# Feed-forward gate/up weight sums: SBUF-sourced accumulate DMAs in place of repeated DRAM loads, with the ACT, DVE and Pool schedules reordered

A Trainium2 kernel in raw Bass, reviewed for correctness before it was run.

## The reference

~~~python
import jax, jax.numpy as jnp
from jax import lax
import numpy as np
D_MODEL = 1024
BATCH = 1
SEQ = 512
DEPTH = 1
DEC_BATCH = 1
DEC_SEQ = 32
PAST_LEN = 256
CHUNK = 64
EPS = 1e-6
NEG = -1e30
N_HEADS_A = 16
N_KV_A = 4
GROUP_A = N_HEADS_A // N_KV_A
HEAD_DIM_A = D_MODEL // N_HEADS_A
WINDOW = 128
WIN_CHUNKS = WINDOW // CHUNK
BAND = (WIN_CHUNKS + 1) * CHUNK
N_HEADS_B = 4
DV_B = D_MODEL // N_HEADS_B
DK_B = DV_B // 2
GATE_RANK = 16
GATE_TAU = 16.0
GLA_BLOCK = 16
D_FF = (((8 * D_MODEL + 2) // 3 + 255) // 256) * 256
WA_Q = N_HEADS_A * HEAD_DIM_A
WA_KV = N_KV_A * HEAD_DIM_A
WB_K = N_HEADS_B * DK_B
WB_V = N_HEADS_B * DV_B
SPLIT_SIZES = (WA_Q, WA_KV, WA_KV, WB_K, WB_K, WB_V, WB_V, GATE_RANK, D_MODEL, D_MODEL)
SPLIT_POINTS = tuple(int(v) for v in np.cumsum(SPLIT_SIZES)[:-1])
P_IN = int(sum(SPLIT_SIZES))
kernel_name = "hybrid_swa_sink_gla_stream_step"
def _rmsnorm(x, g):
    xf = x.astype(jnp.float32)
    y = xf * lax.rsqrt(jnp.mean(xf * xf, axis=-1, keepdims=True) + EPS)
    return (y * g.astype(jnp.float32)).astype(x.dtype)
def _alibi_slopes():
    return 2.0 ** (-8.0 * jnp.arange(1, N_HEADS_A + 1, dtype=jnp.float32) / N_HEADS_A)
def _alibi_band_bias(qpos, kpos):
    qc = qpos // CHUNK
    kc = kpos // CHUNK
    ok = ((kpos[:, None, :] >= 0) & (kc[:, None, :] <= qc[:, :, None])
          & (kc[:, None, :] >= qc[:, :, None] - WIN_CHUNKS))
    dist = jnp.abs(qpos[:, :, None] - kpos[:, None, :]).astype(jnp.float32)
    slopes = _alibi_slopes().reshape(N_KV_A, GROUP_A)
    bias = -slopes[None, :, :, None, None] * dist[:, None, None]
    return jnp.where(ok[:, None, None], bias, NEG)
def _band(x):
    B, T = x.shape[:2]
    nC = T // CHUNK
    xp = jnp.pad(x, ((0, 0), (WINDOW, 0), (0, 0), (0, 0)))
    xc = xp.reshape(B, nC + WIN_CHUNKS, CHUNK, *x.shape[2:])
    return jnp.concatenate([xc[:, j:j + nC] for j in range(WIN_CHUNKS + 1)], axis=2)
def _sink_attend(q, k, v, bias, sinks):
    s = jnp.einsum('bnqhgd,bnkhd->bnhgqk', q, k).astype(jnp.float32) * (HEAD_DIM_A ** -0.5) + bias
    sink = sinks.astype(jnp.float32).reshape(N_KV_A, GROUP_A)[None, None, :, :, None, None]
    m = jnp.maximum(jnp.max(s, axis=-1, keepdims=True), sink)
    p = jnp.exp(s - m)
    p = p / (jnp.sum(p, axis=-1, keepdims=True) + jnp.exp(sink - m))
    return jnp.einsum('bnhgqk,bnkhd->bnqhgd', p.astype(v.dtype), v)
def _gla(q, k, v, log_a, s0):
    B, T = q.shape[:2]
    nb = -(-T // GLA_BLOCK)
    pad = nb * GLA_BLOCK - T
    padf = lambda a: jnp.pad(a, ((0, 0), (0, pad), (0, 0), (0, 0)))
    blk = lambda a: padf(a).reshape(B, nb, GLA_BLOCK, *a.shape[2:]).astype(jnp.float32)
    qb, kb, vb, gb = blk(q), blk(k), blk(v), blk(log_a)
    cum = jnp.cumsum(gb, axis=2)
    last = cum[:, :, -1:]
    q_in = qb * jnp.exp(cum)
    k_in = kb * jnp.exp(-cum)
    k_out = kb * jnp.exp(last - cum)
    causal = jnp.tril(jnp.ones((GLA_BLOCK, GLA_BLOCK), jnp.float32))
    att = jnp.einsum('bnthd,bnshd->bnhts', q_in, k_in) * causal
    o_intra = jnp.einsum('bnhts,bnshv->bnthv', att, vb)
    dec = jnp.exp(last[:, :, 0])
    def step(S, xs):
        q_i, k_o, v_i, d_i = xs
        o = jnp.einsum('bthd,bhdv->bthv', q_i, S)
        S = S * d_i[..., None] + jnp.einsum('bshd,bshv->bhdv', k_o, v_i)
        return S, o
    xs = (jnp.moveaxis(q_in, 1, 0), jnp.moveaxis(k_out, 1, 0), jnp.moveaxis(vb, 1, 0), jnp.moveaxis(dec, 1, 0))
    S_T, o_inter = lax.scan(step, s0.astype(jnp.float32), xs)
    o = o_intra + jnp.moveaxis(o_inter, 0, 1)
    o = o.reshape(B, nb * GLA_BLOCK, *o.shape[3:])[:, :T]
    return o.astype(v.dtype), S_T
def _mix_projections(h, w_in, w_a2, b_a, g_q, g_k):
    B, T, _ = h.shape
    qa, ka, va, qb, kb, vb, rb, a1, ga, gb = jnp.split(h @ w_in, SPLIT_POINTS, axis=-1)
    qa = _rmsnorm(qa.reshape(B, T, N_HEADS_A, HEAD_DIM_A), g_q)
    ka = _rmsnorm(ka.reshape(B, T, N_KV_A, HEAD_DIM_A), g_k)
    va = va.reshape(B, T, N_KV_A, HEAD_DIM_A)
    qb = qb.reshape(B, T, N_HEADS_B, DK_B) * (DK_B ** -0.5)
    kb = kb.reshape(B, T, N_HEADS_B, DK_B)
    vb = vb.reshape(B, T, N_HEADS_B, DV_B)
    z = (a1 @ w_a2 + b_a).astype(jnp.float32)
    log_a = (jax.nn.log_sigmoid(z) / GATE_TAU).reshape(B, T, N_HEADS_B, DK_B)
    return qa, ka, va, qb, kb, vb, log_a, rb, ga, gb
def _merge(x, oa, ob, rb, ga, gb, g_ob, w_out):
    B, T, _ = x.shape
    ob = _rmsnorm(ob, g_ob).reshape(B, T, D_MODEL) * jax.nn.silu(rb)
    m = jax.nn.sigmoid(ga) * oa + jax.nn.sigmoid(gb) * ob
    return x + m @ w_out
def _ffn(x, g, w_gate, w_up, w_down):
    h = _rmsnorm(x, g)
    return x + (jax.nn.silu(h @ w_gate) * (h @ w_up)) @ w_down
def setup_inputs(seed: int = 0) -> dict:
    key = jax.random.key(seed)
    ks = jax.random.split(key, 20)
    nrm = lambda k, shape, s: jax.random.normal(k, shape, jnp.float32) * s
    L = min(WINDOW, PAST_LEN)
    return {
        "x_prompt": nrm(ks[0], (BATCH, SEQ, D_MODEL), 1.0),
        "x_sample": nrm(ks[1], (DEC_BATCH, DEC_SEQ, D_MODEL), 1.0),
        "cache_swa_k": nrm(ks[2], (DEPTH, DEC_BATCH, L, N_KV_A, HEAD_DIM_A), 1.0),
        "cache_swa_v": nrm(ks[3], (DEPTH, DEC_BATCH, L, N_KV_A, HEAD_DIM_A), 1.0),
        "state_gla": nrm(ks[4], (DEPTH, DEC_BATCH, N_HEADS_B, DK_B, DV_B), 0.5),
        "w_in": nrm(ks[5], (DEPTH, D_MODEL, P_IN), D_MODEL ** -0.5),
        "w_a2": nrm(ks[6], (DEPTH, GATE_RANK, WB_K), GATE_RANK ** -0.5),
        "b_a": nrm(ks[7], (DEPTH, WB_K), 0.1),
        "g_q": 1.0 + nrm(ks[8], (DEPTH, HEAD_DIM_A), 0.02),
        "g_k": 1.0 + nrm(ks[9], (DEPTH, HEAD_DIM_A), 0.02),
        "sinks": nrm(ks[10], (DEPTH, N_HEADS_A), 0.5),
        "g_ob": 1.0 + nrm(ks[11], (DEPTH, DV_B), 0.02),
        "w_out": nrm(ks[12], (DEPTH, D_MODEL, D_MODEL), D_MODEL ** -0.5),
        "g_mix": 1.0 + nrm(ks[13], (DEPTH, D_MODEL), 0.02),
        "g_ffn": 1.0 + nrm(ks[14], (DEPTH, D_MODEL), 0.02),
        "w_gate": nrm(ks[15], (DEPTH, D_MODEL, D_FF), D_MODEL ** -0.5),
        "w_up": nrm(ks[16], (DEPTH, D_MODEL, D_FF), D_MODEL ** -0.5),
        "w_down": nrm(ks[17], (DEPTH, D_FF, D_MODEL), D_FF ** -0.5),
    }
def reference(x_prompt, x_sample, cache_swa_k, cache_swa_v, state_gla, w_in, w_a2, b_a,
              g_q, g_k, sinks, g_ob, w_out, g_mix, g_ffn, w_gate, w_up, w_down):
    B, T, _ = x_prompt.shape
    nC = T // CHUNK
    qpos_p = jnp.arange(T, dtype=jnp.int32).reshape(nC, CHUNK)
    kpos_p = (jnp.arange(nC, dtype=jnp.int32)[:, None] * CHUNK - WINDOW
              + jnp.arange(BAND, dtype=jnp.int32)[None, :])
    bias_p = _alibi_band_bias(qpos_p, kpos_p)
    x = x_prompt
    pk, pv, ps = [], [], []
    for l in range(DEPTH):
        h = _rmsnorm(x, g_mix[l])
        qa, ka, va, qb, kb, vb, log_a, rb, ga, gb = _mix_projections(h, w_in[l], w_a2[l], b_a[l], g_q[l], g_k[l])
        oa = _sink_attend(qa.reshape(B, nC, CHUNK, N_KV_A, GROUP_A, HEAD_DIM_A),
                          _band(ka), _band(va), bias_p, sinks[l]).reshape(B, T, D_MODEL)
        ob, s_new = _gla(qb, kb, vb, log_a, jnp.zeros((B, N_HEADS_B, DK_B, DV_B), jnp.float32))
        x = _merge(x, oa, ob, rb, ga, gb, g_ob[l], w_out[l])
        x = _ffn(x, g_ffn[l], w_gate[l], w_up[l], w_down[l])
        pk.append(ka[:, T - WINDOW:])
        pv.append(va[:, T - WINDOW:])
        ps.append(s_new)
    y_prompt = x
    Bd, Tq, _ = x_sample.shape
    L = cache_swa_k.shape[2]
    qpos_s = (PAST_LEN + jnp.arange(Tq, dtype=jnp.int32))[None]
    kpos_s = (PAST_LEN - L + jnp.arange(L + Tq, dtype=jnp.int32))[None]
    bias_s = _alibi_band_bias(qpos_s, kpos_s)
    x = x_sample
    sk, sv, ss = [], [], []
    for l in range(DEPTH):
        h = _rmsnorm(x, g_mix[l])
        qa, ka, va, qb, kb, vb, log_a, rb, ga, gb = _mix_projections(h, w_in[l], w_a2[l], b_a[l], g_q[l], g_k[l])
        k_all = jnp.concatenate([cache_swa_k[l].astype(ka.dtype), ka], axis=1)[:, None]
        v_all = jnp.concatenate([cache_swa_v[l].astype(va.dtype), va], axis=1)[:, None]
        oa = _sink_attend(qa.reshape(Bd, 1, Tq, N_KV_A, GROUP_A, HEAD_DIM_A),
                          k_all, v_all, bias_s, sinks[l]).reshape(Bd, Tq, D_MODEL)
        ob, s_new = _gla(qb, kb, vb, log_a, state_gla[l])
        x = _merge(x, oa, ob, rb, ga, gb, g_ob[l], w_out[l])
        x = _ffn(x, g_ffn[l], w_gate[l], w_up[l], w_down[l])
        sk.append(ka)
        sv.append(va)
        ss.append(s_new)
    y_sample = x
    return (y_prompt, y_sample, jnp.stack(pk), jnp.stack(pv), jnp.stack(ps),
            jnp.stack(sk), jnp.stack(sv), jnp.stack(ss))
_drawn_inputs = setup_inputs
def setup_inputs(seed=0):
    import zlib
    import numpy as np
    out = dict(_drawn_inputs(seed))
    spreads = {}
    factors = {'g_q': 40.533, 'sinks': 200.0, 'g_ob': 8.0, 'g_ffn': 4.048}
    for name, (base, spread) in spreads.items():
        noise = np.random.default_rng([zlib.crc32(name.encode()), seed]).standard_normal(out[name].shape)
        drawn = base * np.exp(spread * noise) if base else spread * noise
        out[name] = __import__('jax').numpy.asarray(drawn.astype(out[name].dtype))
    for name, factor in factors.items():
        out[name] = (out[name] * factor).astype(out[name].dtype)
    return out
~~~

## The kernel before

This version passed the check below.

Parts that the change does not touch are left out, as marked.

~~~python
from contextlib import ExitStack
import numpy as np
import concourse.bass as bass
from concourse import mybir
F32 = mybir.dt.float32
F32R = mybir.dt.float32r
ALU = mybir.AluOpType
ACT = mybir.ActivationFunctionType
P = 128
D = 1024
SEQ = 512
DEC = 32
T = SEQ + DEC
TH = T // 2
KC = D // P
EPS = 1e-6
NEG = -1e30
HEADS_A, KV_A, HD = 16, 4, 64
CHUNK, WINDOW = 64, 128
HEADS_B, DK, DV = 4, 128, 256
RANK = 16
TAU = 16.0
O_QA, O_KA, O_VA = 0, 1024, 1280
O_QB, O_KB, O_VB, O_RB = 1536, 2048, 2560, 3584
O_A1, O_GA, O_GB = 4608, 4624, 5648
RING = 4
LN_EXP, EXP_TANH = "natural_log_exp_and_others", "exp_and_others"
TOK = [(j * P, P) for j in range(SEQ // P)] + [(SEQ, DEC)]
NJ = len(TOK)
SJ = NJ - 1
ROWS_ACT, ROWS_DVE = (0, 2, 4), (1, 3)
SCALE_ACT, SCALE_DVE = (0, 2), (1, 3, 4)
# ... lines 33 to 44 left out
IN_TILES = input_tiles()
N_IN = len(IN_TILES)
TILE_OF = {(kind, i): n for n, (kind, i, _) in enumerate(IN_TILES)}
OUT0 = N_IN
FF_GROUPS = [8, 8, 6]
# ... lines 50 to 55 left out
N_TILES = _n
N_SMALL = 7
USES = [2 if kind in ("vB", "vA", "kA", "qA") else 1 for kind, _, _ in IN_TILES]
USES += [1] * (N_TILES - N_IN)
PAIRS = [(g, GU0[g] + 2 * i) for g, m in enumerate(FF_GROUPS) for i in range(m)]
FIRST = [sum(FF_GROUPS[:g]) for g in range(len(FF_GROUPS))]
PAIR_OF = {}
# ... lines 63 to 65 left out
HK = KC // 2
POST_TILES = [n for n in range(N_IN) if USES[n] == 2]
# ... lines 68 to 71 left out
GH = HEADS_A // KV_A
UNITS = [(g, j) for g in range(KV_A) for j in range(NJ)]
NU = len(UNITS)
NB = 2
LAG = 2
UNIT0 = TILE_OF["ga", 1]
EARLY = 2
SOON = 5
KEYS_OUT = TILE_OF["qA", 2]
# ... lines 81 to 84 left out
GLA_INPUTS = [4 * h + (4 if h else 3) for h in range(HEADS_B)]
GLA_FINISH = [n + (2 if h == HEADS_B - 1 else 1) for h, n in enumerate(GLA_INPUTS)]
# ... lines 87 to 93 left out
NORMS = norm_order()
# ... lines 95 to 99 left out
def mixer_program(nc, x_prompt, x_sample, cache_k, cache_v, state, w_in, w_a2, b_a, g_q, g_k, sinks,
                  g_ob, w_out, g_mix, g_ffn, w_gate, w_up, w_down,
                  y_prompt, y_sample, nk_p, nv_p, ns_p, nk_s, nv_s, ns_s):
    with ExitStack() as ctx:
        def sem(name):
            return ctx.enter_context(nc.semaphore(name))
        def tensor(where, name, shape, dt=F32):
            return where.enter_context(nc.sbuf_tensor(name, shape, dt))
# ... lines 108 to 124 left out
        G_MIX, G_FFN, B_A, G_OB, G_Q, G_K = 0, 8, 16, 20, 22, 23
# ... lines 126 to 145 left out
        CB = tensor(gla, "CB", [P, HEADS_B, NJ, P + 1])
# ... lines 147 to 149 left out
        S = tensor(gla, "S", [P, 3, DV])
# ... lines 151 to 217 left out
        G = [ctx.enter_context(nc.psum_tensor(f"G{s}", [P, 2 * 512], F32)) for s in range(2)]
        X = [ctx.enter_context(nc.psum_tensor(f"X{s}", [P, 2 * 512], F32)) for s in range(2)]
        XB = [X[b // 2][:, 512 * (b % 2):512 * (b % 2) + 512] for b in range(4)]
        TURNED = [X[0], X[1], G[1]]
        BANKS = [[G[1][:, 0:TH], G[1][:, 512:512 + TH], G[0][:, 0:TH], G[0][:, 512:512 + TH]],
# ... lines 223 to 285 left out
        gb_used = sem("gb_used")
        m_ok = sem("m_ok")
        m_hi_ok = sem("m_hi_ok")
        m_lo_ok = sem("m_lo_ok")
        xt_done = sem("xt_done")
        xt_ok = sem("xt_ok")
        x2_sq = sem("x2_sq")
        x2_sum = sem("x2_sum")
        x2_ssq = sem("x2_ssq")
        f_in = sem("f_in")
        f_hi_ok = sem("f_hi_ok")
        f_ok = sem("f_ok")
        in_xcol = [sem("in_xcol0"), sem("in_xcol1")]
        fin_ok = sem("fin_ok")
        x_added = sem("x_added")
        in_s1 = [sem("in_s1_0"), sem("in_s1_1")]
        s1_ok = [sem("s1_ok0"), sem("s1_ok1")]
        s2_ok = [sem("s2_ok0"), sem("s2_ok1")]
        s3_ok = [sem("s3_ok0"), sem("s3_ok1")]
        s4_ok = sem("s4_ok")
        neg_ok = sem("neg_ok")
        neg4_ok = sem("neg4_ok")
        pair_hi = sem("pair_hi")
        pair_lo = sem("pair_lo")
        c4_hi_ok = sem("c4_hi_ok")
        c4_lo_ok = sem("c4_lo_ok")
        prod_done = sem("prod_done")
        p1_ok = sem("p1_ok")
        evicted = sem("evicted")
        gate_ok = sem("gate_ok")
        silu_ok = sem("silu_ok")
# ... lines 317 to 321 left out
        y_out = [sem("y_out0"), sem("y_out1")]
        def raw_free(eng, n):
            before = n - RING
            if before in PAIR_OF:
                q = PAIR_OF[before]
                eng.wait_ge(pair_lo, 3 * q + (1 if PAIRS[q][1] == before else 2))
                if PAIRS[q][1] == before:
                    eng.wait_ge(neg4_ok, q + 1)
            else:
# ... lines 331 to 333 left out
        def _(sp):
            def load_rows(js):
                for j in js:
                    t0, nt = TOK[j]
                    src = x_sample[0] if j == SJ else x_prompt[0, t0:t0 + nt, :]
                    sp.dma_start(xtok[0:nt, j, :], src).then_inc(in_x[j], 16)
            def twice(g):
                return g.unsqueeze(1).broadcast_to([1, 2, HD])
            load_rows(range(NJ))
            for dst, src in [
                    (prow[G_MIX:G_MIX + 8, :], g_mix[0].rearrange("(r n) -> r n", n=P)),
                    (prow[G_FFN:G_FFN + 8, :], g_ffn[0].rearrange("(r n) -> r n", n=P)),
# ... lines 346 to 349 left out
                    (srow[:, :], sinks)]:
                sp.dma_start(dst, src).then_inc(in_small, 16)
            for n, (_kind, _i, runs) in enumerate(IN_TILES):
                if n == 1:
                    sp.wait_ge(in_small, 16 * N_SMALL)
                    sp.wait_ge(in_x[SJ], 16)
                if n >= RING:
                    raw_free(sp, n)
                at = 0
                for col, width in runs:
                    src = w_in[0, :, col:col + width].rearrange("(k p) n -> p k n", p=P)
                    sp.dma_start(wraw[:, n % RING, :, at:at + width], src).then_inc(
                        wload[n % RING], 32 // len(runs))
                    at += width
                if n == RING - 1:
                    for dst, src in [(wa2[:, :], w_a2[0]),
                                     (kc_tok[:, :], cache_k[0, 0].rearrange("t h d -> t (h d)")),
                                     (vc[:, :], cache_v[0, 0].rearrange("t h d -> t (h d)")),
                                     (Sin[:, :, :], state[0, 0].rearrange("h k v -> k h v"))]:
                        sp.dma_start(dst, src).then_inc(in_caches, 16)
            def weights(n, w, row0, kc, col):
                raw_free(sp, n)
                src = w[0, row0:row0 + kc * P, col:col + P].rearrange("(k p) n -> p k n", p=P)
                sp.dma_start(wraw[:, n % RING, 0:kc, :], src).then_inc(wload[n % RING], 32)
            def up_weights(q, n, col):
                raw_free(sp, n)
                src = w_up[0, :, col:col + P].rearrange("(k p) n -> p k n", p=P)
                sp.dma_start(wraw[:, n % RING, HK:KC, :], src[:, HK:KC, :]).then_inc(wload[n % RING], 32)
                if q >= 2:
                    sp.wait_ge(pair_lo, 3 * (q - 1))
                sp.dma_start(csum[q % 2][:, 0], src[:, 0:HK, :]).then_inc(in_s1[q % 2], 16)
            def residual(i):
                if i >= 2:
                    sp.wait_ge(xt_done, i - 1)
                c = slice(i * P, (i + 1) * P)
                sp.dma_start(xcol[:, i % 2, 0:SJ, :], x_prompt[0, :, c].rearrange("(j p) n -> p j n", p=P))\
                    .then_inc(in_xcol[i % 2], 16)
                sp.dma_start(xcol[0:DEC, i % 2, SJ, :], x_sample[0, :, c]).then_inc(in_xcol[i % 2], 16)
            for i in range(RING):
                weights(OUT0 + i, w_out, 0, KC, i * P)
            sp.wait_ge(gb_used, KC)
            sp.wait_ge(qk_done, NU)
            residual(0)
            residual(1)
            for i in range(RING, KC):
                weights(OUT0 + i, w_out, 0, KC, i * P)
                residual(i - 2)
            for g, m in enumerate(FF_GROUPS):
                for i in range(m):
                    c = (FIRST[g] + i) * P
                    weights(GU0[g] + 2 * i, w_gate, 0, KC, c)
                    up_weights(FIRST[g] + i, GU0[g] + 2 * i + 1, c)
                    if g == 0 and i < 2:
                        residual(KC - 2 + i)
                for i in range(KC):
                    weights(DN0[g] + i, w_down, FIRST[g] * P, m, i * P)
        @block.gpsimd
        def _(pool):
            pool.memset(ident[:, :], 0.0).then_inc(pool_step, 1)
            pool.memset(cmask[:, :], 1.0).then_inc(pool_step, 1)
            pool.wait_ge(pool_step, 2)
            pool.affine_select(out=ident[:, :], in_=ident[:, :], compare_op=ALU.not_equal, fill=1.0,
                               base=0, pattern=[[-1, P]], channel_multiplier=1).then_inc(const_pool, 1)
            pool.iota(dist[:, :], pattern=[[-1, 2 * P]], base=P, channel_multiplier=1,
                      allow_small_or_imprecise_dtypes=True).then_inc(const_pool, 1)
            pool.affine_select(out=cmask[:, :], in_=cmask[:, :], compare_op=ALU.is_ge, fill=0.0,
                               base=0, pattern=[[1, P]], channel_multiplier=-1).then_inc(pool_step, 1)
            pool.wait_ge(pool_step, 3)
            cm = cmask[:, :].rearrange("p (b n) -> p b n", b=4)
            pool.affine_select(out=cm, in_=cm, compare_op=ALU.is_ge, fill=0.0, base=0,
                               pattern=[[-32, 4], [0, 32]], channel_multiplier=1).then_inc(const_pool, 1)
            def low_part(slot):
                pool.tensor_tensor(w_lo[:, slot, :, :], wraw[:, slot, :, :],
                                   w_hi[:, slot, :, :].bitcast(F32), ALU.subtract).then_inc(w_split, 1)
            def add_up(dst, q, half, done):
                g, _ = PAIRS[q]
                src = w_up[0, half * HK * P:(half + 1) * HK * P, q * P:(q + 1) * P]
                pool.dma_start(dst, src.rearrange("(k p) n -> p k n", p=P), accum_op=ALU.add).then_inc(done, 16)
            def first_sums(q):
                _, n = PAIRS[q]
                pool.wait_ge(in_s1[q % 2], 16 * (q // 2 + 1))
                add_up(csum[q % 2][:, 0], q, 1, s1_ok[q % 2])
                pool.wait_ge(neg_ok, 2 * q + 1)
                add_up(wraw[:, (n + 1) % RING, 0:HK, :], q, 0, s3_ok[q % 2])
                pool.wait_ge(neg_ok, 2 * q + 2)
                pool.wait_ge(s1_ok[q % 2], 16 * (q // 2 + 1))
                pool.dma_start(csum[q % 2][:, 1], csum[q % 2][:, 0], accum_op=ALU.add).then_inc(s2_ok[q % 2], 16)
            def last_sum(q):
                pool.wait_ge(neg4_ok, q + 1)
                pool.wait_ge(s2_ok[q % 2], 16 * (q // 2 + 1))
                pool.dma_start(csum4[:, :, :], csum[q % 2][:, 1], accum_op=ALU.add).then_inc(s4_ok, 16)
            def lows(ns):
                for n in ns:
                    pool.wait_ge(hi_done, gemms(n + 1))
                    low_part(n % RING)
            lows(range(GU0[0]))
            for g, m in enumerate(FF_GROUPS):
                q0 = FIRST[g]
                first_sums(q0)
                last_sum(q0)
                first_sums(q0 + 1)
                for q in range(q0, q0 + m):
                    if q + 1 < q0 + m:
                        last_sum(q + 1)
                    if q + 2 < q0 + m:
                        first_sums(q + 2)
                lows(range(DN0[g], DN0[g] + KC))
        @block.tensor
        def _(pe):
            def chunk(slot, ps, kc, last, b_hi, b_lo):
                for b in range(2):
                    cols = slice(b * TH, (b + 1) * TH)
                    o = ps[:, 512 * b:512 * b + TH]
                    pe.matmul(o, w_hi[:, slot, kc, :], b_hi[:, kc, cols], start=(kc == 0), stop=False)
                    pe.matmul(o, w_hi[:, slot, kc, :], b_lo[:, kc, cols], start=False, stop=False)
                    mm = pe.matmul(o, w_lo[:, slot, kc, :], b_hi[:, kc, cols], start=False, stop=(kc == last))
                return mm
            pe.wait_ge(const_pool, 1)
            pe.wait_ge(const_dve, 1)
            pe.wait_ge(in_small, 16 * N_SMALL)
            pe.transpose(G[0][:, 0:24], prow[:, :], ident[0:24, 0:24])
# ... lines 471 to 701 left out
            def gate_up(q):
# ... lines 703 to 713 left out
                elif q == FIRST[g]:
                    for r in range(2):
                        pe.wait_ge(set_free[(n + r) % 2], uses_before(n + r))
                pe.wait_ge(pair_lo, 3 * q + 1)
                product(b1, w_hi[:, r0, k1], w_lo[:, r0, k1], fa_hi[:, :, 0], fa_lo[:, :, 0],
                        ready=now(0))
                pe.wait_ge(pair_lo, 3 * q + 3)
                product(b5, c_hi[s][:, 0], c_lo[s][:, 0], fa_hi[:, :, 1], fa_lo[:, :, 1])
                if q == 0:
# ... lines 723 to 742 left out
            for g, m in enumerate(FF_GROUPS):
                for q in range(FIRST[g], FIRST[g] + m):
                    gate_up(q)
                for i in range(KC):
                    n = DN0[g] + i
                    pe.wait_ge(w_split, gemms(n + 1))
                    pe.wait_ge(set_free[n % 2], uses_before(n))
                    if i < 2:
                        pe.wait_ge(evicted, 6 * (FIRST[g] + m - 1))
                    for kc in range(m):
                        if i == 0:
                            pe.wait_ge(mid_ok, FIRST[g] + kc + 1)
                        mm = chunk(n % RING, G[n % 2], kc, m - 1, h_hi, h_lo)
                    mm.then_inc(gemm_done, 1)
                    if g == len(FF_GROUPS) - 1:
                        if i == 0:
                            pe.wait_ge(evicted, 6 * len(PAIRS))
                        if i >= 1:
                            turn_rows(i - 1)
            turn_rows(KC - 1)
        @block.scalar
        def _(act):
            steps = [0]
            def link(ins):
                steps[0] += 1
                ins.then_inc(act_step, 1)
                act.wait_ge(act_step, steps[0])
            def high_part(n):
                act.wait_ge(wload[n % RING], 32 * (n // RING + 1))
                before = n - RING
                if before in PAIR_OF:
                    act.wait_ge(prod_done, 7 * (PAIR_OF[before] + 1))
                elif before >= 0:
                    act.wait_ge(gemm_done, gemms(before + 1))
                act.activation(w_hi[:, n % RING, :, :], wraw[:, n % RING, :, :], ACT.Copy)\
                    .then_inc(pair_hi if n in PAIR_OF else hi_done, 1)
            def negatives(q):
                _, n = PAIRS[q]
                act.wait_ge(wload[n % RING], 32 * (n // RING + 1))
                raw_free(act, n + 1)
                act.activation(wraw[:, (n + 1) % RING, 0:HK, :], wraw[:, n % RING, 0:HK, :], ACT.Copy, scale=-1.0)\
                    .then_inc(neg_ok, 1)
                if q >= 2:
                    act.wait_ge(pair_lo, 3 * (q - 1))
                act.activation(csum[q % 2][:, 1], wraw[:, n % RING, 0:HK, :], ACT.Copy, scale=-1.0)\
                    .then_inc(neg_ok, 1)
            def last_negative(q):
                _, n = PAIRS[q]
                if q >= 1:
                    act.wait_ge(c4_lo_ok, q)
                act.activation(csum4[:, :, :], wraw[:, n % RING, HK:KC, :], ACT.Copy, scale=-1.0)\
                    .then_inc(neg4_ok, 1)
            def up_high_part(q):
                act.wait_ge(s3_ok[q % 2], 16 * (q // 2 + 1))
                high_part(PAIRS[q][1] + 1)
            def sums_high_part(q):
                act.wait_ge(s2_ok[q % 2], 16 * (q // 2 + 1))
                if q >= 2:
                    act.wait_ge(prod_done, 7 * (q - 1))
                act.activation(c_hi[q % 2][:, :], csum[q % 2][:, :], ACT.Copy).then_inc(pair_hi, 1)
            def last_sum_high_part(q):
                act.wait_ge(s4_ok, 16 * (q + 1))
                if q >= 1:
                    act.wait_ge(prod_done, 7 * q)
                act.activation(c4_hi[:, :, :], csum4[:, :, :], ACT.Copy).then_inc(c4_hi_ok, 1)
            act.preload_act_table_set(LN_EXP)
            act.wait_ge(const_dve, 3)
# ... lines 810 to 817 left out
            act.wait_ge(x_sums, len(ROWS_DVE))
            link(act.activation(rs[:, 0:NJ], rv[:, 0:NJ], ACT.Ln, scale=1.0 / D, bias=eps[:, :]))
            act.activation(rt[:, 0:NJ], rs[:, 0:NJ], ACT.Exp, scale=-0.5).then_inc(r_ok, 1)
            high_part(0)
            act.wait_ge(x_root, 1)
# ... lines 823 to 828 left out
            for c in range(KC):
# ... lines 830 to 832 left out
                act.activation(h_hi[:, c, :], TURNED[c % 3][:, 0:T], ACT.Copy,
                               scale=param[:, G_MIX + c:G_MIX + c + 1]).then_inc(h_hi_ok, 1)
            high_part(3)
            def gate_logs(h):
# ... lines 837 to 846 left out
            def gla_exps(h, part):
                if part == 0:
                    if h >= 2:
                        act.wait_ge(gla_state, h - 1)
                    act.wait_ge(cum_ok, HEADS_B)
                    act.activation(dec[:, h % 2, :], CB[:, h, :, P], ACT.Exp, scale=1.0 / TAU).then_inc(e_ok, 1)
                    act.wait_ge(d_ok, 5 * h + 1)
                    act.activation(tB[:, 0:T], tA[:, 0:T], ACT.Exp, scale=1.0 / TAU).then_inc(e_ok, 1)
                    act.activation(tC[:, 0:T], tA[:, 0:T], ACT.Exp, scale=-1.0 / TAU).then_inc(e_ok, 1)
                elif part == 1:
                    act.wait_ge(d_ok, 5 * h + 2)
                    act.activation(tB[:, 0:SEQ], tA[:, 0:SEQ], ACT.Exp, scale=1.0 / TAU).then_inc(e_ok, 1)
                    act.wait_ge(d_ok, 5 * h + 3)
                    act.activation(tC[:, 0:SEQ], tA[:, 0:SEQ], ACT.Exp, scale=1.0 / TAU).then_inc(e_ok, 1)
                else:
                    act.wait_ge(d_ok, 5 * h + 4)
                    act.activation(tB[:, 0:T], tA[:, 0:T], ACT.Exp, scale=1.0 / TAU).then_inc(e_ok, 1)
                    act.wait_ge(d_ok, 5 * h + 5)
                    act.activation(tC[:, :].rearrange("p (c n) -> p c n", n=P), CB[:, h, :, 1:P + 1],
                                   ACT.Exp, scale=1.0 / TAU).then_inc(e_ok, 1)
            def gla_copy_keys(h):
                act.wait_ge(gla_att, h + 1)
                link(act.activation(kot[:, 0:4, :], XB[3].rearrange("p (c n) -> p c n", c=4), ACT.Copy))
                act.activation(kot[0:DEC, SJ, :], XB[2][0:DEC, P:2 * P], ACT.Copy).then_inc(gla_kot, 1)
            def gla_copy_out(h):
                act.wait_ge(gla_out, h + 1)
# ... lines 873 to 879 left out
            def root():
                link(act.activation(rs[:, :], rv[:, :], ACT.Ln))
                act.activation(rt[:, :], rs[:, :], ACT.Exp, scale=-0.5).then_inc(r_ok, 1)
            def free_raw(n):
                last = [m for m in POST_TILES if m < n and m % 2 == n % 2]
# ... lines 885 to 888 left out
            def read_out(n):
# ... lines 890 to 893 left out
                if kind == "a1":
                    act.activation(h2(a1T[:, :]), ps[0:RANK], ACT.Copy).then_inc(set_free[s], 1)
                elif kind in ("kB", "qB"):
                    if i >= 2:
                        act.wait_ge(gla_out, i - 1)
                    dst = (kT if kind == "kB" else qT)[:, i % 2, :]
                    act.activation(h2(dst), ps, ACT.Copy,
                                   scale=1.0 if kind == "kB" else float(DK) ** -0.5).then_inc(set_free[s], 1)
                elif kind in ("vB", "vA"):
                    free_raw(n)
                    act.activation(h2(raw[:, s, :]), ps, ACT.Copy).then_inc(set_free[s], 1)
                elif kind in ("kA", "qA"):
                    free_raw(n)
                    act.wait_ge(gla_ssq, sum(gla_tile(h, 2) < n for h in range(HEADS_B)))
                    link(act.activation(h2(sq[:, s, :]), ps, ACT.Square))
                    g = G_K if kind == "kA" else G_Q
                    act.activation(h2(raw[:, s, :]), ps, ACT.Copy, scale=param[:, g:g + 1]).then_inc(set_free[s], 1)
                elif kind == "ga":
                    if i == 0:
                        act.wait_ge(gla_norm, HEADS_B)
                        for r in range(2):
                            act.wait_ge(s_out[r], 32 * HEADS_B // 2)
                    act.activation(h2(gaT[:, i, :]), ps, ACT.Tanh, scale=0.5).then_inc(set_free[s], 1)
                elif kind == "rb":
                    if i >= 1:
                        act.wait_ge(set_free[s], uses_before(n))
                    act.activation(h2(th[:, 0, :]), ps, ACT.Tanh, scale=0.5).then_inc(tanh_ok, 1)
                elif kind == "gb":
                    if i >= 1:
                        act.wait_ge(gb_used, i)
                    act.activation(h2(th[:, 1, :]), ps, ACT.Tanh, scale=0.5).then_inc(set_free[s], 1)
            def keys_out():
                act.wait_ge(kt_done, 1)
                link(act.activation(kout[:, 0, :], XB[0][:, 0:2 * P], ACT.Copy))
                link(act.activation(kcT[:, :, :], XB[2][:, 0:2 * P].rearrange("p (u n) -> p u n", u=2), ACT.Copy))
                act.activation(kout[0:DEC, 1, :], XB[1][0:DEC, 0:2 * P], ACT.Copy).then_inc(kt_out, 1)
                act.wait_ge(kt_out, 1)
                act.dma_start(nk_p[0, 0].rearrange("t h d -> t (h d)"), kout[:, 0, :]).then_inc(out_sem, 16)
                act.dma_start(nk_s[0, 0].rearrange("t h d -> t (h d)"), kout[0:DEC, 1, :]).then_inc(out_sem, 16)
                for dst, src in ((kST, kAT), (kcS, kcT)):
                    act.dma_start(dst[0:HD, :, :], src[HD:P, :, :]).then_inc(k_swapped, 16)
                    act.dma_start(dst[HD:P, :, :], src[0:HD, :, :]).then_inc(k_swapped, 16)
                for i in range(2):
                    n = TILE_OF["vA", i]
# ... lines 938 to 952 left out
            def unit_copy(u, a):
# ... lines 954 to 958 left out
                if j < SJ and lo == 0:
                    act.activation(probT[:, a, :, :, :], src, ACT.Copy).then_inc(pt_copied, 1)
                    return
                for kt in range(lo // P, 2):
# ... lines 963 to 971 left out
            def merged_high_part(i):
                act.wait_ge(m_ok, i + 1)
                dst = e_hi if i < EARLY else h_hi
                act.activation(dst[:, i, :], obT[:, i, :], ACT.Copy).then_inc(m_hi_ok, 1)
            for n in range(N_IN):
                for h in range(HEADS_B):
# ... lines 978 to 1023 left out
            for i in range(KC):
                n = OUT0 + i
                act.wait_ge(xt_done, i + 1)
                if i >= 2:
                    act.wait_ge(set_free[n % 2], uses_before(n))
                act.activation(xTi[:, i % 2, :], X[0][:, 0:T], ACT.Copy).then_inc(xt_ok, 1)
                act.wait_ge(fin_ok, i + 1)
                dst, src = (fa_hi[:, i], fin[:, 0:2]) if i < HK else (fb_hi[:, i - HK], fin[:, :])
                act.activation(dst, src, ACT.Copy).then_inc(f_hi_ok, 1)
                if i >= 2:
                    act.wait_ge(x2_sum, i - 1)
                act.activation(sq[:, i % 2, :], x2T[:, i, :], ACT.Square).then_inc(x2_sq, 1)
                if n + RING < GU0[0]:
                    high_part(n + RING)
                if i == KC - 4:
                    negatives(0)
                    last_negative(0)
                if i == KC - 2:
                    high_part(GU0[0])
                    up_high_part(0)
                    sums_high_part(0)
                    negatives(1)
            act.preload_act_table_set(LN_EXP)
# ... lines 1047 to 1049 left out
            def gate_tanh(q):
                act.wait_ge(gate_ok, q + 1)
                if q >= 1:
                    act.wait_ge(mid_ok, q)
                act.activation(tn, sg, ACT.Tanh, scale=0.5).then_inc(silu_ok, 1)
            def copy_p1(q):
                act.wait_ge(prod_done, 7 * q + 1)
                if q >= 1:
                    act.wait_ge(evicted, 6 * (q - 1) + 1)
                act.activation(p1[:, :], BANKS[q % 2][0], ACT.Copy).then_inc(p1_ok, 1)
            def mid_high_part(q):
                g, _ = PAIRS[q]
                act.wait_ge(fa_ok, q + 1)
                if q == FIRST[g] and g >= 1:
                    act.wait_ge(gemm_done, gemms(DN0[g - 1] + KC))
                act.activation(h_hi[:, q - FIRST[g], :], tn, ACT.Copy).then_inc(mid_hi_ok, 1)
            for g, m in enumerate(FF_GROUPS):
                for q in range(FIRST[g], FIRST[g] + m):
                    last_sum_high_part(q)
                    if q > FIRST[g]:
                        gate_tanh(q - 1)
                    copy_p1(q)
                    if q + 1 < FIRST[g] + m:
                        high_part(PAIRS[q + 1][1])
                        up_high_part(q + 1)
                    else:
                        high_part(DN0[g])
                        high_part(DN0[g] + 1)
                    if q > FIRST[g]:
                        mid_high_part(q - 1)
                    if q + 1 < FIRST[g] + m:
                        last_negative(q + 1)
                        sums_high_part(q + 1)
                    if q + 2 < FIRST[g] + m:
                        negatives(q + 2)
                gate_tanh(FIRST[g] + m - 1)
                mid_high_part(FIRST[g] + m - 1)
                if g == len(FF_GROUPS) - 1:
                    break
                for i in range(2, KC):
                    high_part(DN0[g] + i)
                q = FIRST[g + 1]
                negatives(q)
                last_negative(q)
                high_part(PAIRS[q][1])
                up_high_part(q)
                sums_high_part(q)
                negatives(q + 1)
            def rows_out(i):
                act.wait_ge(yt_done, i + 1)
                if i >= 2:
                    act.wait_ge(y_out[i % 2], 32 * (i // 2))
                link(act.activation(ytok[:, i % 2, 0:4, :], X[i % 2][:, 0:SEQ].rearrange("p (j n) -> p j n", n=P),
                                    ACT.Copy))
                act.activation(ytok[0:DEC, i % 2, SJ, :], X[i % 2][0:DEC, SEQ:SEQ + P], ACT.Copy).then_inc(y_ok, 1)
                act.wait_ge(y_ok, i + 1)
                c = slice(i * P, (i + 1) * P)
# ... lines 1107 to 1109 left out
            for i in range(2, KC):
                high_part(DN0[-1] + i)
                if i >= RING:
                    rows_out(i - RING)
# ... lines 1114 to 1119 left out
        def _(dve):
            steps = [0]
            def link(ins):
                steps[0] += 1
                ins.then_inc(dve_step, 1)
                dve.wait_ge(dve_step, steps[0])
            def refine(x, r, t, done=None):
                link(dve.scalar_tensor_tensor(out=t, in0=x, scalar=-0.5, in1=r, op0=ALU.mult, op1=ALU.mult))
                link(dve.tensor_tensor(t, t, r, ALU.mult))
# ... lines 1129 to 1131 left out
                else:
                    ins.then_inc(done, 1)
            dve.memset(ones[:, :], 1.0).then_inc(const_dve, 1)
            dve.memset(rv[:, 0:NJ], 1.0).then_inc(const_dve, 1)
# ... lines 1136 to 1254 left out
            def gla_states(h):
# ... lines 1256 to 1264 left out
                dve.scalar_tensor_tensor(out=Ssmp[:, h % 2, :], in0=Sin[:, h, :], scalar=dec[:, h % 2, SJ:SJ + 1],
                                         in1=XB[3][:, 0:DV], op0=ALU.mult, op1=ALU.add).then_inc(gla_state, 1)
            def mean_square(ps, scale, read):
                dve.tensor_scalar(h2(rv[:, :]), halves(ps), scale, EPS, ALU.mult, ALU.add).then_inc(*read)
            def gla_add(h):
                dve.wait_ge(gla_sq, h + 1)
# ... lines 1271 to 1283 left out
            def second_use(n):
# ... lines 1285 to 1287 left out
                if kind in ("vB", "vA"):
                    dst = vB[:, (i // 2) % 2] if kind == "vB" else vA
                    f = slice((i % 2) * P, (i % 2) * P + P)
                    link(dve.tensor_copy(dst[:, 0:4, f], ps[:, 0:SEQ].rearrange("p (j n) -> p j n", n=P)))
                    dve.tensor_copy(dst[0:DEC, SJ, f], ps[0:DEC, SEQ:SEQ + P]).then_inc(set_free[s], 1)
                else:
                    mean_square(ps, 1.0 / HD, (set_free[s], 1))
# ... lines 1295 to 1299 left out
                    dst = kAT if kind == "kA" else qAT
                    dve.tensor_tensor(dst[:, i, :], raw[:, s, :], rt[:, :], ALU.mult).then_inc(norm_done, 1)
            def biases(pair):
                if pair == 0:
# ... lines 1304 to 1448 left out
            def low_parts(q, k):
# ... lines 1450 to 1454 left out
                else:
                    lo, raw_w, hi = c_lo[q % 2][:, :], csum[q % 2][:, :], c_hi[q % 2][:, :]
                dve.tensor_tensor(lo, raw_w, hi.bitcast(F32), ALU.subtract).then_inc(pair_lo, 1)
            def last_sum_low_part(q):
                dve.wait_ge(c4_hi_ok, q + 1)
                dve.tensor_tensor(c4_lo[:, :, :], csum4[:, :, :], c4_hi[:, :, :].bitcast(F32), ALU.subtract)\
# ... lines 1461 to 1466 left out
            def evict_7(q):
# ... lines 1468 to 1472 left out
                dve.tensor_tensor(up[:, TH:T], b5, up[:, TH:T], ALU.add).then_inc(evicted, 1)
            def evict_2(q):
                dve.wait_ge(prod_done, 7 * q + 5)
                dve.tensor_tensor(sg[:, 0:TH], BANKS[q % 2][0], rt[:, 0:TH], ALU.mult).then_inc(evicted, 1)
            def evict_4(q):
                dve.wait_ge(prod_done, 7 * q + 6)
                dve.tensor_tensor(up[:, 0:TH], BANKS[q % 2][3], u2[:, :], ALU.add).then_inc(evicted, 1)
# ... lines 1480 to 1488 left out
            def mid_low_part(q):
                i = q - FIRST[PAIRS[q][0]]
                dve.wait_ge(mid_hi_ok, q + 1)
                dve.tensor_tensor(h_lo[:, i, :], tn, h_hi[:, i, :].bitcast(F32), ALU.subtract).then_inc(mid_ok, 1)
# ... lines 1493 to 1502 left out
                f_low_part(i)
                add_squares(i)
                if i == KC - 2:
                    for part in range(3):
                        low_parts(0, part)
            k = len(NORMS)
            dve.wait_ge(x2_ssq, 1)
            mean_square(X[1], 1.0 / D, (norm_done, 1))
            dve.wait_ge(norm_done, k + 1)
            dve.wait_ge(r_ok, k + 2)
            refine(rv[:, :], rt[:, :], rs[:, :])
            link(dve.tensor_scalar(rv[:, :], rt[:, :], 0.5, None, ALU.mult))
            for g, m in enumerate(FF_GROUPS):
                for q in range(FIRST[g], FIRST[g] + m):
                    more = q + 1 < FIRST[g] + m
                    last_sum_low_part(q)
                    if q > FIRST[g]:
                        gated(q - 1)
                    if more:
                        low_parts(q + 1, 0)
                    evict_6(q)
                    if q > FIRST[g]:
                        mid_low_part(q - 1)
                    evict_7(q)
                    if more:
                        low_parts(q + 1, 1)
                    evict_2(q)
                    if more:
                        low_parts(q + 1, 2)
                    evict_4(q)
                    evict_3(q)
                gated(FIRST[g] + m - 1)
                mid_low_part(FIRST[g] + m - 1)
                for i in range(KC):
                    n = DN0[g] + i
                    dve.wait_ge(gemm_done, gemms(n + 1))
                    x = x2T[:, i, :]
                    if g or i:
                        dve.wait_ge(x_added, g * KC + i)
                    dve.tensor_tensor(h2(rs[:, :]), halves(G[n % 2]), h2(rv[:, :]), ALU.mult)\
                        .then_inc(set_free[n % 2], 1)
                    dve.wait_ge(set_free[n % 2], uses_before(n) + 1)
                    dve.tensor_tensor(x, x, rs[:, :], ALU.add).then_inc(x_added, 1)
                    if i == KC - 2 and g < len(FF_GROUPS) - 1:
                        for part in range(3):
                            low_parts(FIRST[g + 1], part)
_INS = ["x_prompt", "x_sample", "cache_swa_k", "cache_swa_v", "state_gla", "w_in", "w_a2", "b_a", "g_q", "g_k",
        "sinks", "g_ob", "w_out", "g_mix", "g_ffn", "w_gate", "w_up", "w_down"]
_OUTS = [(1, SEQ, D), (1, DEC, D), (1, 1, WINDOW, KV_A, HD), (1, 1, WINDOW, KV_A, HD),
         (1, 1, HEADS_B, DK, DV), (1, 1, DEC, KV_A, HD), (1, 1, DEC, KV_A, HD), (1, 1, HEADS_B, DK, DV)]
def kernel(**inputs):
# ... lines 1554 to 1557 left out
    for name in _INS:
        a = np.ascontiguousarray(inputs[name])
        arrays[f"in_{name}_dram"] = a
        args.append(nc.dram_tensor(f"in_{name}_dram", a.shape, mybir.dt.from_np(a.dtype),
                                   kind="ExternalInput").ap())
    for i, shape in enumerate(_OUTS):
        args.append(nc.dram_tensor(f"out_{i}_dram", shape, F32, kind="ExternalOutput").ap())
# ... lines 1565 to 1568 left out
~~~

## The change

The seven-product gate/up step needs four weight sums per pair: U0+U1, U0+U1-G0, U0-G0 and U0+U1-G0-G1. This version loads the up tile once, whole, and builds the sums on chip. ACT copies U0 and -G0 into `csum`, and Pool accumulate DMAs then add SBUF sources, so `w_up` is no longer fetched several times from DRAM. `first_sums` is split so that the U0+U1 and U0-G0 additions run side by side before `second_sum`. The ACT and DVE loops are reordered so that the late fourth sum no longer heads each trip.

~~~diff
--- before.py
+++ after.py
@@ -297,9 +297,8 @@
         f_ok = sem("f_ok")
         in_xcol = [sem("in_xcol0"), sem("in_xcol1")]
         fin_ok = sem("fin_ok")
         x_added = sem("x_added")
-        in_s1 = [sem("in_s1_0"), sem("in_s1_1")]
         s1_ok = [sem("s1_ok0"), sem("s1_ok1")]
         s2_ok = [sem("s2_ok0"), sem("s2_ok1")]
         s3_ok = [sem("s3_ok0"), sem("s3_ok1")]
         s4_ok = sem("s4_ok")
@@ -370,15 +369,8 @@
             def weights(n, w, row0, kc, col):
                 raw_free(sp, n)
                 src = w[0, row0:row0 + kc * P, col:col + P].rearrange("(k p) n -> p k n", p=P)
                 sp.dma_start(wraw[:, n % RING, 0:kc, :], src).then_inc(wload[n % RING], 32)
-            def up_weights(q, n, col):
-                raw_free(sp, n)
-                src = w_up[0, :, col:col + P].rearrange("(k p) n -> p k n", p=P)
-                sp.dma_start(wraw[:, n % RING, HK:KC, :], src[:, HK:KC, :]).then_inc(wload[n % RING], 32)
-                if q >= 2:
-                    sp.wait_ge(pair_lo, 3 * (q - 1))
-                sp.dma_start(csum[q % 2][:, 0], src[:, 0:HK, :]).then_inc(in_s1[q % 2], 16)
             def residual(i):
                 if i >= 2:
                     sp.wait_ge(xt_done, i - 1)
                 c = slice(i * P, (i + 1) * P)
@@ -397,9 +389,9 @@
             for g, m in enumerate(FF_GROUPS):
                 for i in range(m):
                     c = (FIRST[g] + i) * P
                     weights(GU0[g] + 2 * i, w_gate, 0, KC, c)
-                    up_weights(FIRST[g] + i, GU0[g] + 2 * i + 1, c)
+                    weights(GU0[g] + 2 * i + 1, w_up, 0, KC, c)
                     if g == 0 and i < 2:
                         residual(KC - 2 + i)
                 for i in range(KC):
                     weights(DN0[g] + i, w_down, FIRST[g] * P, m, i * P)
@@ -420,20 +412,16 @@
                                pattern=[[-32, 4], [0, 32]], channel_multiplier=1).then_inc(const_pool, 1)
             def low_part(slot):
                 pool.tensor_tensor(w_lo[:, slot, :, :], wraw[:, slot, :, :],
                                    w_hi[:, slot, :, :].bitcast(F32), ALU.subtract).then_inc(w_split, 1)
-            def add_up(dst, q, half, done):
-                g, _ = PAIRS[q]
-                src = w_up[0, half * HK * P:(half + 1) * HK * P, q * P:(q + 1) * P]
-                pool.dma_start(dst, src.rearrange("(k p) n -> p k n", p=P), accum_op=ALU.add).then_inc(done, 16)
             def first_sums(q):
-                _, n = PAIRS[q]
-                pool.wait_ge(in_s1[q % 2], 16 * (q // 2 + 1))
-                add_up(csum[q % 2][:, 0], q, 1, s1_ok[q % 2])
-                pool.wait_ge(neg_ok, 2 * q + 1)
-                add_up(wraw[:, (n + 1) % RING, 0:HK, :], q, 0, s3_ok[q % 2])
+                r1 = (PAIRS[q][1] + 1) % RING
                 pool.wait_ge(neg_ok, 2 * q + 2)
+                pool.dma_start(csum[q % 2][:, 0], wraw[:, r1, HK:KC, :], accum_op=ALU.add).then_inc(s1_ok[q % 2], 16)
+                pool.dma_start(wraw[:, r1, 0:HK, :], csum[q % 2][:, 1], accum_op=ALU.add).then_inc(s3_ok[q % 2], 16)
+            def second_sum(q):
                 pool.wait_ge(s1_ok[q % 2], 16 * (q // 2 + 1))
+                pool.wait_ge(s3_ok[q % 2], 16 * (q // 2 + 1))
                 pool.dma_start(csum[q % 2][:, 1], csum[q % 2][:, 0], accum_op=ALU.add).then_inc(s2_ok[q % 2], 16)
             def last_sum(q):
                 pool.wait_ge(neg4_ok, q + 1)
                 pool.wait_ge(s2_ok[q % 2], 16 * (q // 2 + 1))
@@ -445,15 +433,19 @@
             lows(range(GU0[0]))
             for g, m in enumerate(FF_GROUPS):
                 q0 = FIRST[g]
                 first_sums(q0)
+                second_sum(q0)
+                first_sums(q0 + 1)
                 last_sum(q0)
-                first_sums(q0 + 1)
+                second_sum(q0 + 1)
                 for q in range(q0, q0 + m):
+                    if q + 2 < q0 + m:
+                        first_sums(q + 2)
                     if q + 1 < q0 + m:
                         last_sum(q + 1)
                     if q + 2 < q0 + m:
-                        first_sums(q + 2)
+                        second_sum(q + 2)
                 lows(range(DN0[g], DN0[g] + KC))
         @block.tensor
         def _(pe):
             def chunk(slot, ps, kc, last, b_hi, b_lo):
@@ -777,14 +769,14 @@
                 act.activation(w_hi[:, n % RING, :, :], wraw[:, n % RING, :, :], ACT.Copy)\
                     .then_inc(pair_hi if n in PAIR_OF else hi_done, 1)
             def negatives(q):
                 _, n = PAIRS[q]
-                act.wait_ge(wload[n % RING], 32 * (n // RING + 1))
-                raw_free(act, n + 1)
-                act.activation(wraw[:, (n + 1) % RING, 0:HK, :], wraw[:, n % RING, 0:HK, :], ACT.Copy, scale=-1.0)\
-                    .then_inc(neg_ok, 1)
+                for r in (n, n + 1):
+                    act.wait_ge(wload[r % RING], 32 * (r // RING + 1))
                 if q >= 2:
                     act.wait_ge(pair_lo, 3 * (q - 1))
+                    act.wait_ge(s4_ok, 16 * (q - 1))
+                act.activation(csum[q % 2][:, 0], wraw[:, (n + 1) % RING, 0:HK, :], ACT.Copy).then_inc(neg_ok, 1)
                 act.activation(csum[q % 2][:, 1], wraw[:, n % RING, 0:HK, :], ACT.Copy, scale=-1.0)\
                     .then_inc(neg_ok, 1)
             def last_negative(q):
                 _, n = PAIRS[q]
@@ -1064,25 +1056,24 @@
                     act.wait_ge(gemm_done, gemms(DN0[g - 1] + KC))
                 act.activation(h_hi[:, q - FIRST[g], :], tn, ACT.Copy).then_inc(mid_hi_ok, 1)
             for g, m in enumerate(FF_GROUPS):
                 for q in range(FIRST[g], FIRST[g] + m):
-                    last_sum_high_part(q)
+                    more = q + 1 < FIRST[g] + m
                     if q > FIRST[g]:
                         gate_tanh(q - 1)
                     copy_p1(q)
-                    if q + 1 < FIRST[g] + m:
-                        high_part(PAIRS[q + 1][1])
-                        up_high_part(q + 1)
-                    else:
-                        high_part(DN0[g])
-                        high_part(DN0[g] + 1)
+                    high_part(PAIRS[q + 1][1] if more else DN0[g])
                     if q > FIRST[g]:
                         mid_high_part(q - 1)
-                    if q + 1 < FIRST[g] + m:
-                        last_negative(q + 1)
-                        sums_high_part(q + 1)
                     if q + 2 < FIRST[g] + m:
                         negatives(q + 2)
+                    last_sum_high_part(q)
+                    if more:
+                        up_high_part(q + 1)
+                        sums_high_part(q + 1)
+                        last_negative(q + 1)
+                    else:
+                        high_part(DN0[g] + 1)
                 gate_tanh(FIRST[g] + m - 1)
                 mid_high_part(FIRST[g] + m - 1)
                 if g == len(FF_GROUPS) - 1:
                     break
@@ -1514,23 +1505,23 @@
             link(dve.tensor_scalar(rv[:, :], rt[:, :], 0.5, None, ALU.mult))
             for g, m in enumerate(FF_GROUPS):
                 for q in range(FIRST[g], FIRST[g] + m):
                     more = q + 1 < FIRST[g] + m
-                    last_sum_low_part(q)
                     if q > FIRST[g]:
                         gated(q - 1)
                     if more:
                         low_parts(q + 1, 0)
                     evict_6(q)
                     if q > FIRST[g]:
                         mid_low_part(q - 1)
                     evict_7(q)
+                    last_sum_low_part(q)
+                    evict_2(q)
                     if more:
                         low_parts(q + 1, 1)
-                    evict_2(q)
+                    evict_4(q)
                     if more:
                         low_parts(q + 1, 2)
-                    evict_4(q)
                     evict_3(q)
                 gated(FIRST[g] + m - 1)
                 mid_low_part(FIRST[g] + m - 1)
                 for i in range(KC):
~~~

## The check

The check is the build for the chip, then a run in the instruction-level simulator with its race detector on. The run must end, and the outputs must be finite and agree with the reference within bounds. The ways it can end:

A. it passes
B. a data race: two accesses to the same memory (SBUF, PSUM or DRAM) that nothing orders, a PSUM bank conflict among them
C. a semaphore race: a wait that different increments can meet, or an increment or clear that is not ordered with a wait and can change what the wait sees
D. deadlock or hang: instructions wait on each other for ever, whether the build finds the cycle, the simulator stops, or the run times out
E. NaN or inf turns up in an output or on the way
F. wrong values: finite, but they differ from the reference by more than the check allows
G. a read of memory that was never written or still holds another tile's data, or an access out of bounds
H. the build refuses the kernel: no space, an operand or instruction that the hardware rules do not allow, or a check of the builder such as low-precision accumulation
I. the chip stops the program with an error

## The review, before the run

**Sums.** `csum[:,0]` = U0, then += U1. `wraw[r1,0:HK]` = U0, then += -G0. `csum[:,1]` = -G0, then += U0+U1. These are the old values with addends commuted. Shapes are [128,4,128] on both sides. SBUF-to-SBUF accumulate from Pool was already used for `csum` and `csum4`. Safe.

**csum reuse.** `negatives(q)` now runs before `last_sum_high_part(q-2)`. The added `act.wait_ge(s4_ok, 16 * (q - 1))` covers the fourth-sum DMA's read of `csum[:,1]`. `pair_lo >= 3(q-1)` covers the DVE read and, through `s2_ok`, the second sum. `second_sum` waits on both `s1_ok` and `s3_ok` before overwriting `csum[:,1]`. Safe.

**First use of csum.** ACT now writes `csum[:,0]`, which SP used to load. Waiting on `wload` of the up tile inherits the SP waits that preceded that load. Safe.

**Semaphore counts.**
- `weights` adds 32 to `wload`, as `up_weights` did.
- `neg_ok` still gains 2 per pair, and Pool waits for 2q+2.
- `s1_ok`, `s2_ok` and `s3_ok` gain 16 per pair of their parity. The next same-parity DMA starts only after the earlier waits.
- `s4_ok` never has two DMAs in flight, because `last_negative(q+1)` needs `c4_lo_ok >= q+1`.
- `in_s1` has no remaining user.

**Deadlock.** On trip q, ACT `negatives(q+2)` needs `last_sum(q)`, which Pool issued on trip q-1 or in the preamble. `last_sum(q+1)` needs `last_negative(q+1)`, which needs DVE `last_sum_low_part(q)`, which needs ACT `last_sum_high_part(q)` earlier on the same trip. In the preamble, `first_sums(q0+1)` needs `negatives(q0+1)`, which follows `sums_high_part(q0)`; of Pool's sums that needs only `second_sum(q0)`, already issued. `evict_6` and `evict_7` should not need the fourth sum, since its product appears to be the seventh. No cycle found.

**Raw up slot: least trust.** The slot has a new asynchronous reader:
`pool.dma_start(csum[q % 2][:, 0], wraw[:, r1, HK:KC, :], accum_op=ALU.add).then_inc(s1_ok[q % 2], 16)`.
The SP load that reuses the slot is guarded by the unchanged `raw_free`. For an up tile that means `pair_lo >= 3q+2`. That count follows `low_parts(q,1)`, which follows `up_high_part(q)`, which of the sum semaphores waits only on `s3_ok`. Nothing there waits on `s1_ok`.

Inside a group the hole is closed by accident. SP first loads the gate tile and waits on `neg4_ok >= q+1`. `last_negative(q)` now follows `sums_high_part(q)`, which waited on `s2_ok`, and Pool issued that DMA after waiting on `s1_ok`.

The first pair of each group (q = 0, 8, 16) is different. `negatives(q); last_negative(q)` run before `up_high_part(q)` and `sums_high_part(q)`, so `neg4_ok` says nothing about the first sum.

With real numbers, counting 53 input tiles, pair 0 is tiles 61 and 62, and the up tile sits in slot 2. Tile 66, the up tile of pair 2, goes to the same slot. SP waits for `pair_lo >= 1`, `neg4_ok >= 1` and `pair_lo >= 2`, then writes all of `wraw[:, 2, 0:8, :]`. The first-sum DMA reads `wraw[:, 2, 4:8, :]`. Its completion reaches SP only through `s1_ok`, `s2_ok`, `pair_hi = 3` and `pair_lo = 3`, one count beyond the wait. `residual(7)` waits on `xt_done >= 6`, which adds nothing.

The first-sum DMA is issued before the `s3_ok` DMA on the same queue. The Trainium skill's page "DMA: Bandwidth & Descriptors" says that completion is not ordered between DMAs on one queue. Values would very likely be right in simulated time, but a happens-before detector has grounds to report the write against the read. The old code had no such read: its U1 addend came from DRAM. Waiting for `pair_lo >= 3q+3`, or for `s1_ok`, would close it.

**Remaining doubt.** The detector might treat one Pool DMA queue as FIFO, or credit increments beyond the waited count. Either would hide this.

Chances: A 0.36, B 0.52, C 0.03, D 0.04, E 0.01, F 0.02, G 0.01, H 0.01, I 0.00.
Forecast: B.

## The result

The version passed the check. It also gave the right result on a Trainium2 chip.

## An earlier try

An earlier version of this change failed with a data race:

~~~text
RaceCondition: Single-core race (core 0)
WRITE(csum0) without proper synchronization with prior op READ(csum0) that updates s4_ok to 16, but this WRITE only waited on s4_ok >= 0. The prior op is SDMA packets on SWDGE queue 0 (qPoolDynamic) engines 0,1,2,3,4,5,6,7,8,9,10,11,12,13,14,15 (#5 on engine 0).
Prior Instruction I-515 :  PL DMACopy wait:S[s2_ok0]>=16 out=[dt.float32@csum4_set:[[512, 128], [1, 512]]] in=[dt.float32@csum0_set+512:[[1024, 128], [1, 512]]] queue=qPoolDynamic mode=Copy oob_is_err=True cce_op=AluOpType.add single_packet=False ant_dge_precooked=False  update:S[s4_ok]+=16
Current Instruction I-8981 : ACT Activation out=[dt.float32@csum0_set+512:[[1024, 128], [1, 512]]] in=[dt.float32@wraw_set+1024:[[4096, 128], [1, 512]], 0, -1, 0] func=ActivationFunctionType.Copy  update:S[neg_ok]++1
~~~

From that version to this one:

~~~diff
--- before.py
+++ after.py
@@ -768,18 +768,19 @@
                     act.wait_ge(gemm_done, gemms(before + 1))
                 act.activation(w_hi[:, n % RING, :, :], wraw[:, n % RING, :, :], ACT.Copy)\
                     .then_inc(pair_hi if n in PAIR_OF else hi_done, 1)
             def negatives(q):
                 _, n = PAIRS[q]
                 for r in (n, n + 1):
                     act.wait_ge(wload[r % RING], 32 * (r // RING + 1))
                 if q >= 2:
                     act.wait_ge(pair_lo, 3 * (q - 1))
+                    act.wait_ge(s4_ok, 16 * (q - 1))
                 act.activation(csum[q % 2][:, 0], wraw[:, (n + 1) % RING, 0:HK, :], ACT.Copy).then_inc(neg_ok, 1)
                 act.activation(csum[q % 2][:, 1], wraw[:, n % RING, 0:HK, :], ACT.Copy, scale=-1.0)\
                     .then_inc(neg_ok, 1)
             def last_negative(q):
                 _, n = PAIRS[q]
                 if q >= 1:
                     act.wait_ge(c4_lo_ok, q)
                 act.activation(csum4[:, :, :], wraw[:, n % RING, HK:KC, :], ACT.Copy, scale=-1.0)\
                     .then_inc(neg4_ok, 1)
~~~

## Which parts matter

Each of these was run through the same check:

- the change without its part at lines 455 to 787 (from `first_sums(q + 2)`) of the kernel before: failed with a data race ("RaceCondition: Single-core race (core 0) / WRITE(wraw) without proper synchronization with prior op WRITE(wraw) that updates wload2 to 512, but this WRITE only waited on wload2 >= 480. The prior op is SDMA packets on HWDGE queue of SP (qSPDynamicHW) engines 0,1,2,3,4,5,6,7,8,9,10,11,12,13,14,15 (#90 on engine 0). / Prior Instruction I-209 :  SP DMACopy wait:S[w_split]>=59 out=[dt.float32@wraw_set+2048:[[4096, 128], [128, 8], [1, 128]]] in=[dt.float32@in_w_up_dram_set:[[2816, 128], [360448, 8], [1, 128]]] queue=qSPDynamicHW mode=Copy oob_is_err=True cce_o")

## Why

**`csum[:,1]` against the fourth sum.** This place is decided by a run. `last_sum(q)` reads `csum[q % 2][:, 1]`, and `negatives(q + 2)` overwrites it. In the kernel before, `last_sum_high_part(q)` headed ACT's trip and waited for `s4_ok`, so `negatives(q + 2)` came after that read. The change moves it behind `negatives(q + 2)`.

The earlier try made the move without a new wait, and the detector reported the write against the read. The report fits pair 0. Pool's DMAs run `first_sums(0)` (two), `second_sum(0)`, `first_sums(1)` (two), `last_sum(0)`, which is #5 counted from zero. The ACT input at `wraw_set+1024` is slot 1, and tile 65, the gate tile of pair 2, lies in slot 1. The added `act.wait_ge(s4_ok, 16 * (q - 1))` asks for 16 there. `last_sum(0)` itself waits only for `neg4_ok >= 1` and `s2_ok`, and `first_sums(1)`, ahead of it on Pool, needs `negatives(1)`, which ACT ran earlier, so the wait can be met.

**The up tile's load.** SP now fills all eight row blocks of the up slot. The new `negatives` therefore waits on `wload` for both `n` and `n + 1`. The run without the part that holds this change failed on `wraw` with `wload2 >= 480` waited and 512 needed: 512 is 32 × 16, tile 62, the up tile of pair 0. The old `negatives` wrote `-G0` into rows `0:HK` of that slot and, of the two loads, waited only for the gate tile's. That was sound while SP loaded rows `HK:KC` alone. The printed message stops before it names the second writer; the old ACT write is the first one in the code.

**The up slot's reuse.** The first-sum DMA reads `wraw[:, r1, HK:KC, :]`. For pair 0 the next load of that slot, tile 66, waits only for `pair_lo >= 1`, `neg4_ok >= 1` and `pair_lo >= 2`. In the printed lines, none of these counts depends on `s1_ok`. The likely order goes through `up_high_part(0)`, which waits for `s3_ok`.

The `s3_ok` DMA is issued after the first-sum DMA on the same Pool queue. The Trainium skill's page "DMA: Bandwidth & Descriptors" says that, within one queue of one engine, a completed later descriptor means the earlier one has finished reading. It also says that all 16 engines post a software-generated DMA's increment. So a full `s3_ok` implies that the first sum's source has been read. The hazard is a write after a read, so by that rule the finished read covers it. Issuing the two DMAs in the other order would lose this; that was not run.

**Within Pool.** `second_sum` waits for `s1_ok`, whose data it reads, and for `s3_ok`, because that DMA reads the `csum[:,1]` it is about to change. `first_sums` waits for `neg_ok >= 2q + 2`, so ACT has read rows `0:HK` of the up slot before they are added to. Removing any of these waits was not run.

**Progress.** On ACT's trip q, `negatives(q + 2)` waits for `last_sum(q)`. Pool issues that in the preamble or on trip q - 1, after `last_negative(q)`, which ACT ran earlier. DVE runs `last_sum_low_part(q)` before `low_parts(q + 1, 1)`, matching ACT's `last_sum_high_part(q)` before `up_high_part(q + 1)`.

**Values.** The additions take the same addends in the same grouping, with some operands swapped.

**Not settled.** Nothing shown says which rule the detector used for the up slot. Its reports list engines and a position on engine 0, but do not show that queue position counts as order. Lines left out of `low_parts` could also add a wait.

## On a chip

A simulator pass leaves open whether, on real DMA engines, the first sum's read of the up slot always ends before SP reloads it; the guarantee rests on the skill page on DMA, for reads within one engine's queue. The chip gave the right result, which agrees with this but does not prove the order for every timing.

## The review in hindsight

The forecast of a race was wrong. The decisive step was: "Its completion reaches SP only through `s1_ok`, `s2_ok`, `pair_hi = 3` and `pair_lo = 3`, one count beyond the wait." The error was to assume that only the DMA's own semaphore can show that its source is free. The support, "completion is not ordered between DMAs on one queue", took a rule about finished writes and applied it to a read.

The same page states that an earlier descriptor in an engine's queue has finished reading when a later one completes. `first_sums` issues the `s1_ok` DMA and then the `s3_ok` DMA from Pool, and `up_high_part` waits for `s3_ok`. Asking whether the hazard was a read or a write would have pointed to A. The review did name this possibility, under its remaining doubt, but gave it the smaller weight.

It was right that the `s4_ok` wait covers the fourth sum's read of `csum[:,1]`, which the earlier try confirms, that the wait on `wload` of the up tile makes ACT's first write of `csum[:,0]` safe, and that no cycle of waits stops the run.

## What to carry to other kernels

When work is reordered inside an engine's loop, list the buffer reuses that were protected only because some wait stood earlier in the trip, and restate that wait where it is now needed; the missing `s4_ok` wait was such a case. When a load grows to cover more of a slot, check every other access to the newly covered bytes against that load; the run with the part left out reported a write to `wraw` that was not ordered after the up tile's load. Before calling two DMAs on one queue unordered, ask whether the earlier one must have finished reading or writing, and whether the later one's increments come from every engine that the earlier one used: within one queue of one engine, the skill page says that a later descriptor's completion guarantees the earlier one's reading but not its writing. The ordering that the page recommends is still a wait on the first DMA's own semaphore.
